# A change to a kernel

A Trainium2 kernel in raw Bass for eight cores. Each change is traced through the code before it is run; then its result is given, and at the end why.

## The inputs

From the reference program:

~~~python
D_MODEL = 1024
BATCH = 8
SEQ = 4096
DEPTH = 1
GRID_W = 64
CTX_LEN = 256
FOURIER_WIDTH = D_MODEL // 2
FOURIER_GROUPS = 4
FOURIER_GROUP_DIM = FOURIER_WIDTH // FOURIER_GROUPS
LRU_WIDTH = D_MODEL
LRU_HEADS = 8
LRU_HEAD_DIM = LRU_WIDTH // LRU_HEADS
LRU_CONV_W = 4
LRU_C = 8.0
N_DIR = 2
D_FF = 2816
N_MOD = 6
RMS_EPS = 1e-6
IN_WIDTH = FOURIER_WIDTH + 2 * LRU_WIDTH + 2 * D_MODEL
def setup_inputs(seed: int = 0) -> dict:
    key = jax.random.key(seed)
    ks = jax.random.split(key, 24)
    f32 = jnp.float32
    L, D, R, F = DEPTH, D_MODEL, LRU_WIDTH, FOURIER_WIDTH
    def nrm(k, shape, scale):
        return jax.random.normal(k, shape, f32) * scale
    a_target = jax.random.uniform(ks[12], (L, N_DIR, R), f32, 0.9, 0.999)
    sig = a_target ** (1.0 / LRU_C)
    lru_lambda = jnp.log(sig) - jnp.log1p(-sig)
    return {
        "x": nrm(ks[0], (BATCH, SEQ, D), 1.0),
        "c": nrm(ks[1], (BATCH, D), 1.0),
        "ctx": nrm(ks[2], (BATCH, CTX_LEN, D), 1.0),
        "c_ctx": nrm(ks[3], (D,), 1.0),
        "mod_w": nrm(ks[4], (L, D, N_MOD * D), 0.5 * D ** -0.5),
        "mod_b": nrm(ks[5], (L, N_MOD * D), 0.02),
        "norm1_g": 1.0 + nrm(ks[6], (L, D), 0.02),
        "norm2_g": 1.0 + nrm(ks[7], (L, D), 0.02),
        "w_in": nrm(ks[8], (L, D, IN_WIDTH), D ** -0.5),
        "lru_conv_w": nrm(ks[9], (L, LRU_CONV_W, R), LRU_CONV_W ** -0.5),
        "lru_conv_b": nrm(ks[10], (L, R), 0.02),
        "lru_ga_w": nrm(ks[11], (L, N_DIR, LRU_HEADS, LRU_HEAD_DIM, LRU_HEAD_DIM), LRU_HEAD_DIM ** -0.5),
        "lru_ga_b": nrm(ks[13], (L, N_DIR, R), 0.02),
        "lru_gx_w": nrm(ks[14], (L, N_DIR, LRU_HEADS, LRU_HEAD_DIM, LRU_HEAD_DIM), LRU_HEAD_DIM ** -0.5),
        "lru_gx_b": nrm(ks[15], (L, N_DIR, R), 0.02),
        "lru_lambda": lru_lambda,
        "w_fourier": nrm(ks[16], (L, F, D), F ** -0.5),
        "w_lru_out": nrm(ks[17], (L, R, D), R ** -0.5),
        "w_o": nrm(ks[18], (L, D, D), D ** -0.5),
        "ffn_w_up": nrm(ks[19], (L, D, 2 * D_FF), D ** -0.5),
        "ffn_conv_w": nrm(ks[20], (L, 3, 3, 2 * D_FF), 1.0 / 3.0),
        "ffn_conv_b": nrm(ks[21], (L, 2 * D_FF), 0.02),
        "ffn_w_down": nrm(ks[22], (L, D_FF, D), D_FF ** -0.5),
        "final_g": 1.0 + nrm(ks[23], (D,), 0.02),
    }
~~~

## The kernel

This version passes the check below. Parts that the changes do not touch are left out, as marked.

~~~python
import itertools
import numpy as np
import ml_dtypes
import concourse.bass as bass
import concourse.mybir as mybir
from concourse.bass_utils import run_bass_kernel_spmd
AF = mybir.ActivationFunctionType
ALU = mybir.AluOpType
F32 = mybir.dt.float32
BF16 = mybir.dt.bfloat16
SB_BASE = 16640
SB_END = 229344
NTOK = 4096
D = 1024
NCTX = 256
DFF = 2816
EPS = 1e-6
YSCALE = float(1.0 / np.sqrt(4096.0 * 128.0))
NB = 8
class Q:
    def __init__(self, e, passed):
        self.e = e
        self.passed = passed
    def wait_ge(self, sem, v):
        if v > 0 and self.passed.get(sem, 0) < v:
            self.passed[sem] = v
            self.e.wait_ge(SEM[sem], v + BASE.get(sem, 0))
SEM = {}
BASE = {}
COUNT = {}
def inc(name, n=1):
    COUNT[name] += n
    return SEM[name], n
def build_program():
    nc = bass.Bass("TRN2", target_bir_lowering=False)
    def din(name, shape, dt=F32):
        return nc.dram_tensor(name, list(shape), dt, kind="ExternalInput").ap()
# ... lines 38 to 66 left out
    out_d = nc.dram_tensor("out", [NTOK, D], F32, kind="ExternalOutput").ap()
    win_s = nc.dram_tensor("win_s", [18, 128, 2048], BF16, kind="Internal").ap()
    wf_s = nc.dram_tensor("wf_s", [4, 128, 1024], BF16, kind="Internal").ap()
    wr_s = nc.dram_tensor("wr_s", [4, 128, 2048], BF16, kind="Internal").ap()
    wo_s = nc.dram_tensor("wo_s", [4, 128, 2048], BF16, kind="Internal").ap()
    wu_s = nc.dram_tensor("wu_s", [22, 128, 2048], BF16, kind="Internal").ap()
    wd_s = nc.dram_tensor("wd_s", [2, 128, 22, 512], BF16, kind="Internal").ap()
    zf_s = nc.dram_tensor("zf_s", [NTOK, 512], BF16, kind="Internal").ap()
    y_s = nc.dram_tensor("y_s", [8, 128, 4, 512], BF16, kind="Internal").ap()
    gate_s = nc.dram_tensor("gate_s", [8, 8, 128, 2, 512], F32, kind="Internal").ap()
    r_s = nc.dram_tensor("r_s", [8, 128, 4096], BF16, kind="Internal").ap()
    h2_s = nc.dram_tensor("h2_s", [128, 8, 2112], BF16, kind="Internal").ap()
    z1_s = nc.dram_tensor("z1_s", [32, 128, 512], BF16, kind="Internal").ap()
    x1_s = nc.dram_tensor("x1_s", [NTOK, D], F32, kind="Internal").ap()
    ps = [nc.alloc_psum_tensor(f"ps{i}", [128, 512], F32) for i in range(8)]
    class Alloc:
        def __init__(self, off):
            self.off = off
        def __call__(self, name, shape, dtype):
            n = 2 if dtype == BF16 else 4
            for d in shape[1:]:
                n *= d
            off, self.off = self.off, self.off + (n + 63) // 64 * 64
            assert self.off <= SB_END, (name, self.off)
            return nc.alloc_sbuf_tensor_at(name, list(shape), dtype, offset=off)
# ... lines 92 to 102 left out
    lcw = sb("lcw", [128, 8, 4], F32)
    lcb = sb("lcb", [128, 8], F32)
    gab = sb("gab", [128, 2, 8], F32)
    gxb = sb("gxb", [128, 2, 8], F32)
# ... lines 107 to 109 left out
    FBQ = sb("FBQ", [128, 44, 4], F32)
    I32 = sb("I32", [128, 32], BF16)
    small = sb("small", [128, 64], F32)
    SEL = sb("SEL", [2, 128], F32)
    EPS_AP = sb("EPS_AP", [128, 1], F32)
    QUARTER = sb("QUARTER", [128, 1], F32)
    G2ROW = sb("G2ROW", [128, D], F32)
    FGROW = sb("FGROW", [128, D], F32)
# ... lines 118 to 120 left out
    GA = sb("GA", [128, 2048], BF16)
    GX = sb("GX", [128, 2048], BF16)
    DYN = (sb.off + 63) // 64 * 64
    HB = [Alloc(DYN + 8192 * i)(f"HB{i}", [128, 8, 512], BF16) for i in range(NB)]
    R_OFF = DYN + 65536
    al = Alloc(R_OFF)
    ZXH = al("ZXH", [128, 4100], BF16)
    late_off = al.off
    WLX = al("WLX", [128, 8, 128], BF16)
    WLY = al("WLY", [128, 8, 128], BF16)
    WLF = [al(f"WLF{i}", [128, 8, 128], BF16) for i in range(2)]
    WLR = [al(f"WLR{i}", [128, 8, 128], BF16) for i in range(2)]
    lru_off = al.off
    LU = al("LU", [128, 4096], F32)
    LUB = al("LUB", [128, 4096], BF16)
    LSET = [(al(f"LR{i}", [128, 1024], F32), al(f"LI{i}", [128, 1024], F32), al(f"LA{i}", [128, 1024], F32)) for i in range(2)]
    LDG = al("LDG", [128, 2, 4, 128], BF16)
    LCAR = al("LCAR", [128, 16], F32)
    GTL = al("GTL", [128, 4096], BF16)
    GR = [al(f"GR{i}", [128, 512], F32) for i in range(4)]
    y_off = al.off
    LH1 = al("LH1", [128, 4096], F32)
    LHB = al("LHB", [128, 1024], F32)
    LSET.append((al("LR2", [128, 1024], F32), al("LI2", [128, 1024], F32), al("LA2", [128, 1024], F32)))
    Y = Alloc(y_off)("Y", [128, 4, 4096], BF16)
# ... lines 146 to 149 left out
    def need(names, soft=False):
        for n in names.split():
            handle, total = free.pop() if free and not soft else (nc.alloc_semaphore(name=n), 0)
            SEM[n], BASE[n], COUNT[n] = handle, total, total
    def over(names):
        for n in names.split():
            free.append((SEM[n], COUNT[n]))
# ... lines 157 to 164 left out
                def _(e):
                    pe(Q(e, passed["pe"]))
            if act:
                @block.scalar
                def _(e):
                    act(Q(e, passed["act"]))
            if dve:
                @block.vector
                def _(e):
                    dve(Q(e, passed["dve"]))
            if pool:
                @block.gpsimd
                def _(e):
                    pool(Q(e, passed["pool"]))
            if sp:
                @block.sync
                def _(e):
                    sp(Q(e, passed["sp"]))
    def act_norm_stats(q, i, xt, junk):
        e, sc = q.e, small[:, (2 * i) % 64:(2 * i) % 64 + 2]
        e.activation(out=junk[:], in_=xt, func=AF.Square, accum_out=sc[:, 0:1]).then_inc(*inc("n_sum"))
        q.wait_ge("n_sum", i + 1)
        e.activation(out=sc[:, 1:2], in_=sc[:, 0:1], func=AF.Sqrt, bias=EPS_AP[:, 0:1], scale=1.0 / D).then_inc(*inc("n_rms"))
    def dve_norm_scale(q, i, xt, xs):
        e, sc = q.e, small[:, (2 * i) % 64:(2 * i) % 64 + 2]
        q.wait_ge("n_rms", i + 1)
        e.reciprocal(out=sc[:, 1:2], in_=sc[:, 1:2]).then_inc(*inc("n_rcp"))
        q.wait_ge("n_rcp", i + 1)
        q.wait_ge("n_tr", 2 * (i - 1))
        e.tensor_scalar(out=xs[i % 2][:], in0=xt, scalar1=sc[:, 1:2], scalar2=None, op0=ALU.mult).then_inc(*inc("n_xs"))
    def pe_norm_transpose(q, i, xs, banks, evicted):
        e = q.e
        q.wait_ge("n_xs", i + 1)
        for half in range(2):
            q.wait_ge("n_eva" if half == 0 else "n_evd", evicted)
            for c in range(4):
                kc = half * 4 + c
                ins = e.transpose(ps[banks[half]][:, c * 128:(c + 1) * 128], xs[i % 2][:, kc * 128:(kc + 1) * 128], identf[:])
            ins.then_inc(*inc("n_tr"))
    def act_norm_evict(q, i, scol, bcol, dst, bank):
        q.wait_ge("n_tr", 2 * i + 1)
        for kc in range(4):
            ins = q.e.activation(out=dst(kc), in_=ps[bank][:, kc * 128:(kc + 1) * 128], func=AF.Identity,
                                 bias=bcol[:, kc:kc + 1], scale=scol[:, kc:kc + 1])
        ins.then_inc(*inc("n_eva"))
    def dve_norm_evict(q, i, scol, bcol, dst, bank):
        q.wait_ge("n_tr", 2 * i + 2)
        for kc in range(4, 8):
            ins = q.e.tensor_scalar(out=dst(kc), in0=ps[bank][:, (kc - 4) * 128:(kc - 3) * 128], scalar1=scol[:, kc:kc + 1],
                                    scalar2=bcol[:, kc:kc + 1], op0=ALU.mult, op1=ALU.add)
        ins.then_inc(*inc("n_evd"))
    need("modin silu rowmm rowcp modmm mrow modtr modcp sel fgt lamt")
    al = Alloc(DYN)
    MW = al("MW", [128, 8, 6144], BF16)
    MROW = al("MROW", [2, 6144], F32)
    MBROW = al("MBROW", [2, 6144], F32)
    CV = al("CV", [128, 8, 2], F32)
    SCB = al("SCB", [128, 8, 2], BF16)
    FGT = al("FGT", [2, D], F32)
# ... lines 224 to 226 left out
    def sp_mod(q):
        e = q.e
        e.dma_start(out=CV[:], in_=cvec_d).then_inc(*inc("modin", 16))
        e.dma_start(out=MBROW[:], in_=modb_d).then_inc(*inc("modin", 16))
        for dst, src in ((identf, idf_d), (identb, idb_d), (cc, cc_d), (n1g, n1g_d), (n2g, n2g_d), (lcw, lcw_d), (lcb, lcb_d),
                         (gab, gab_d), (gxb, gxb_d), (cneg, lam_d), (I32, i32_d), (FBQ, fbq_d)):
            e.dma_start(out=dst[:], in_=src).then_inc(*inc("consts", 16))
        q.wait_ge("sel", 3)
        e.dma_start(out=FGT[0:1, :], in_=fg_d).then_inc(*inc("fgt", 16))
    def convert_win(e, m):
        k = 0 if m < 6 else 1 + (m - 6) // 4
        e.dma_start(out=win_s[m].rearrange("p (kc c) -> p kc c", c=256), in_=win_v[m]).then_inc(*inc(f"cv_win{k}", 16))
    def pool_mod(q):
        e = q.e
        for i in range(6):
            e.dma_start(out=MW[:, :, i * 1024:(i + 1) * 1024], in_=modw_v[:, :, i * 1024:(i + 1) * 1024]).then_inc(*inc(f"mw{i}", 16))
        e.dma_start(out=GA[:], in_=ga_d).then_inc(*inc("gates", 16))
        e.dma_start(out=GX[:], in_=gx_d).then_inc(*inc("gates", 16))
        for m in range(6):
            convert_win(e, m)
    def act_mod(q):
        e = q.e
        q.wait_ge("modin", 32)
        e.activation(out=SCB[:], in_=CV[:], func=AF.Silu).then_inc(*inc("silu"))
        for r, row in enumerate((G1ROW, G2ROW, FGROW)):
            for hc in range(2):
                q.wait_ge("rowmm", 2 * r + hc + 1)
                e.activation(out=row[:, hc * 512:(hc + 1) * 512], in_=ps[3 + hc][:], func=AF.Copy, scale=0.5 if r == 0 else 1.0).then_inc(*inc("rowcp"))
        q.wait_ge("consts", 192)
        e.activation(out=cneg[:], in_=cneg[:], func=AF.Exp, scale=-1.0).then_inc(*inc("lamt"))
        q.wait_ge("lamt", 1)
        e.activation(out=cneg[:], in_=cneg[:], func=AF.Ln, bias=1.0).then_inc(*inc("lamt"))
    def pe_mod(q):
        e = q.e
# ... lines 261 to 310 left out
    WA = al("WA", [128, 6, 8, 256], BF16)
    XA = [al(f"XA{i}", [128, 4, D], F32) for i in range(2)]
    JUNK = al("JUNK", [128, D], BF16)
    XS = [al(f"XS{i}", [128, D], F32) for i in range(2)]
    ZFO = [al(f"ZFO{i}", [128, 4, 512], BF16) for i in range(3)]
# ... lines 316 to 322 left out
    HLC = al("HLC", [128, 8, 256], BF16)
    ZXC = al("ZXC", [128, 8, 260], BF16)
    assert al.off <= R_OFF
    x_v = x_d.rearrange("(b j p) d -> b p j d", p=128, j=4)
    def ctx_dst(j):
        return lambda kc: HLC[:, kc, j * 128:(j + 1) * 128]
    def gate_slot(h):
        return h // 2, 4 + h // 2, slice((h % 2) * 256, (h % 2) * 256 + 256)
    def sp_ctx(q):
        e = q.e
        e.dma_start(out=XA[0][:, 0:2, :], in_=ctx_d.rearrange("(j p) d -> p j d", p=128)).then_inc(*inc("ctx", 16))
        e.dma_start(out=XA[1][:], in_=x_v[0]).then_inc(*inc("xa1", 16))
        q.wait_ge("cv_win0", 96)
        e.dma_start(out=WA[:].rearrange("p m kc c -> p m (kc c)"), in_=win_s[0:6].rearrange("m p f -> p m f")).then_inc(*inc("wa", 16))
# ... lines 337 to 359 left out
    def act_ctx(q):
# ... lines 361 to 369 left out
        for d in range(2):
            q.wait_ge("c_gmm", d + 1)
            q.wait_ge("c_h", 8 * d)
            for h in range(8):
                b_r, b_i, cs_ = gate_slot(h)
                e.activation(out=kR[:, h, :], in_=ps[b_r][:, cs_], func=AF.Tanh, bias=gab[:, d, h:h + 1], scale=0.5).then_inc(*inc("c_tanh"))
                e.activation(out=kI[:, h, :], in_=ps[b_i][:, cs_], func=AF.Tanh, bias=gxb[:, d, h:h + 1], scale=0.5).then_inc(*inc("c_tanh"))
            q.wait_ge("c_tanh", 16 * (d + 1))
            for h in range(8):
                e.activation(out=kA[:, h, :], in_=kR[:, h, :], func=AF.Exp, bias=cnegh[:, d, h:h + 1], scale=cnegh[:, d, h:h + 1]).then_inc(*inc("c_exp"))
            q.wait_ge("c_exp", 16 * d + 8)
            for h in range(8):
                e.activation(out=kR[:, h, :], in_=kR[:, h, :], func=AF.Exp, bias=cneg[:, d, h:h + 1], scale=cneg[:, d, h:h + 1]).then_inc(*inc("c_exp"))
            q.wait_ge("c_exp", 16 * d + 16)
            e.activation(out=kR[:], in_=kR[:], func=AF.Sqrt, bias=QUARTER[:, 0:1], scale=-0.25).then_inc(*inc("c_sq"))
    def dve_ctx(q):
        e = q.e
# ... lines 387 to 391 left out
        for k in range(4):
            q.wait_ge("c_u", 8 * k)
            for h in range(8):
                if k == 0:
                    ins = e.tensor_scalar(out=kU[:, h, :], in0=ZXC[:, h, 0:256], scalar1=lcw[:, h, 0:1], scalar2=lcb[:, h:h + 1], op0=ALU.mult, op1=ALU.add)
                else:
                    ins = e.scalar_tensor_tensor(out=kU[:, h, :], in0=ZXC[:, h, k:k + 256], scalar=lcw[:, h, k:k + 1], in1=kU[:, h, :], op0=ALU.mult, op1=ALU.add)
# ... lines 399 to 416 left out
    def pool_ctx(q):
        q.wait_ge("c_u", 32)
        q.e.tensor_copy(out=kUB[:], in_=kU[:]).then_inc(*inc("c_ub"))
# ... lines 420 to 422 left out
    N_A = 2
    NTILE = 32
    zf_v = zf_s.rearrange("(b j p) d -> b p j d", p=128, j=4)
    def a_dst(n):
        return lambda kc: HB[n // 4][:, kc, (n % 4) * 128:(n % 4 + 1) * 128]
    def a_in(n):
        return XA[(n // 4 + 1) % 2][:, n % 4, :]
    def a_banks(n):
        return (0, 1) if n % 2 == 0 else (2, 3)
    def sp_a(q):
        e = q.e
        def keep(blk):
            q.wait_ge("a_zfd", 4 * blk + 4)
            e.dma_start(out=zf_v[blk], in_=ZFO[blk % 3][:]).then_inc(*inc(f"zf_st{blk % 3}", 16))
# ... lines 437 to 446 left out
        def prepare(n):
            pe_norm_transpose(q, N_A + n, XS, a_banks(n), N_A + n - 1)
# ... lines 449 to 461 left out
    def act_a(q):
        def stats(n):
            q.wait_ge(f"xa{(n // 4 + 1) % 2}", 16 * (n // 8 + 1))
            act_norm_stats(q, N_A + n, a_in(n), JUNK)
        stats(0)
        for n in range(NTILE):
            if n + 1 < NTILE:
                stats(n + 1)
            act_norm_evict(q, N_A + n, S1[:, 0, :], B1[:, 0, :], a_dst(n), a_banks(n)[0])
    def dve_a(q):
        e = q.e
        def keep(n):
            q.wait_ge("a_zfmm", n + 1)
            q.wait_ge(f"zf_st{n // 4 % 3}", 16 * (n // 12))
            e.tensor_copy(out=ZFO[n // 4 % 3][:, n % 4, :], in_=ps[4 + n % 4][:]).then_inc(*inc("a_zfd"))
# ... lines 477 to 490 left out
    def pool_a(q):
        e = q.e
        e.memset(ZXH[:, 0:2], 0.0).then_inc(*inc("zxpad"))
        e.memset(ZXH[:, 4098:4100], 0.0).then_inc(*inc("zxpad"))
        for m in range(6, 18):
            convert_win(e, m)
# ... lines 497 to 501 left out
    ZZ = al("ZZ", [128, 32, 512], BF16)
    FT = al("FT", [128, 17, 512], BF16)
    FK = al("FK", [128, 128], BF16)
    PQB = [al(f"PQB{i}", [128, 2, 256], BF16) for i in range(2)]
    assert al.off <= y_off
    al = Alloc(lru_off)
    TIN = [al(f"TIN{i}", [128, 4, 512], BF16) for i in range(4)]
# ... lines 509 to 512 left out
    Y_V = [Y[:, g, :].rearrange("p (k r) -> p r k", r=32) for g in range(4)]
    units = [(0, 16)] + [(2 * i - 1, 2 * i) for i in range(1, 8)] + [(15,)]
    NEV = 4 * len(units)
    def cos_row(k1):
        return {0: 0, 16: 1}.get(k1, 2 * k1)
    def w_head(panel, h):
        return win_s[panel + h // 2].rearrange("p (kc c) -> p kc c", c=256)[:, :, (h % 2) * 128:(h % 2) * 128 + 128]
# ... lines 520 to 524 left out
        def tin(b):
            e.dma_start(out=TIN[b % 4][:], in_=zin_v[:, 4 * b:4 * b + 4, :]).then_inc(*inc(f"f_in{b % 4}", 16))
# ... lines 527 to 561 left out
        def spectrum(ev):
            u, g = ev // 4, ev % 4
            q.wait_ge("f_pq", ev - 3)
            for i, k1 in enumerate(units[u]):
                f = cos_row(k1)
                q.wait_ge(f"f_z{f // 8}", 16)
                o = ps[ev % 4][:, 256 * i:256 * i + 256]
                pair = k1 not in (0, 16)
                ins = e.matmul(o, lhsT=ZZ[:, f, g * 128:(g + 1) * 128], rhs=FT[:, k1, 0:256], start=True, stop=not pair)
                if pair:
                    ins = e.matmul(o, lhsT=ZZ[:, f + 1, g * 128:(g + 1) * 128], rhs=FT[:, k1, 256:512], start=False, stop=True)
            ins.then_inc(*inc("f_mm"))
# ... lines 574 to 601 left out
        def mirror(ev):
            u, g = ev // 4, ev % 4
            k1 = units[u][0]
            k = len(units[u])
            q.wait_ge("f_cc", ev + 1)
            src = ps[5 + 2 * (ev % 2)][:, 0:128 * k].rearrange("p (i c) -> p i c", c=128)
            dst = Y_V[g][:, 32 - k1 - k + 1:32 - k1 + 1, :][:, ::-1, ::-1]
            e.activation(out=dst, in_=src, func=AF.Copy, scale=YSCALE).then_inc(*inc("f_ya"))
# ... lines 610 to 635 left out
    def pool_f(q):
        e = q.e
        for m in range(4):
            e.dma_start(out=wf_s[m].rearrange("p (kc c) -> p kc c", c=256), in_=wf_v[m]).then_inc(*inc("cv_w3", 16))
        for m in range(4):
            e.dma_start(out=wr_s[m].rearrange("p (kc c) -> p kc c", c=256), in_=wr_v[m]).then_inc(*inc("cv_w3", 16))
        for m in range(4):
            e.dma_start(out=wo_s[m].rearrange("p (kc c) -> p kc c", c=1024), in_=wo_v[m]).then_inc(*inc("cv_w3", 16))
# ... lines 644 to 646 left out
    need("y_st wlx wly wlf0 wlf1 wlr0 wlr1 gst0 gst1 gst2 gst3 rst0 rst1 rst2 rst3 "
         "l_dg l_unit l_eva l_evd l_ub l_gmm l_tanh l_exp l_aa l_sq l_b l_bu l_h l_car l_hs l_ro")
    TH, TW, NH = 1024, 512, 4
    def dirs(h):
        return (0, 1) if h % 2 == 0 else (1, 0)
    def quarters(d):
        return list(range(NH)) if d == 0 else list(range(NH - 1, -1, -1))
    def conv_order(h):
        return list(range(NH)) if h == 0 else quarters(dirs(h - 1)[1])
    def segment(g):
        h, s = g // 8, g % 8
        di, oi = s // 4, s % 4
        d = dirs(h)[di]
        return h, di, d, oi, quarters(d)[oi]
    BESIDE = ("cv cv gf gr gf gr cv cv gf gr gf", "zx gf zx gr zx gr zx gf gr", "zx gr zx zx zx zy zy zy zy", "cv cv gf gr gf cv cv zy zy zy zy")
    SPLIT = (3, 5)
    unit_no, unit_evicted, unit_list = {}, [], {}
    done = {"l_eva": 0, "l_evd": 0}
    def plan(w, kinds):
        h, p = w // 4, w % 4
        out = []
        for kind in kinds.split():
            head = h + 1 if kind == "zx" or (kind == "cv" and p == 3) else h
            if head > 7:
                continue
            k = len([1 for key in unit_no if key[0] == kind and key[1] == head])
            unit_no[kind, head, k] = len(unit_evicted)
            who = "l_evd" if kind in ("cv", "zx") else "l_eva"
            done[who] += 1
            out.append((kind, head, k, len(unit_evicted)))
            unit_evicted.append((who, done[who]))
        unit_list[w] = out
    plan(-1, "cv cv cv cv")
    for w in range(32):
        plan(w, BESIDE[w % 4])
    gate_no = {}
    for w in range(32):
        for kind, head, k, u in unit_list[w]:
            if kind in ("gf", "gr"):
                gate_no[kind, head, k] = len(gate_no)
    def evicted(q, kind, head, k):
        q.wait_ge(*unit_evicted[unit_no[kind, head, k]])
    def computed(q, kind, head, k):
        q.wait_ge("l_unit", unit_no[kind, head, k] + 1)
    def cv_tile(head, k):
        return 2 * conv_order(head)[k // 2] + k % 2
    def zy_tile(head, k):
        return 2 * quarters(dirs(head)[1])[k // 2] + k % 2
    def pe_l(q):
        e = q.e
        q.wait_ge("gates", 32)
        q.wait_ge("zxpad", 2)
        def beside(kind, head, k, u):
            if u >= 4:
                q.wait_ge(*unit_evicted[u - 4])
            bank = ps[4 + u % 4]
            if kind == "cv":
                q.wait_ge("l_dg", head + 1)
                if head > 0:
                    evicted(q, "zx", head, 7)
                c0 = cv_tile(head, k) * TW
                for tap in range(4):
                    ins = e.matmul(bank[:], lhsT=LDG[:, head % 2, tap, :], rhs=ZXH[:, c0 + tap:c0 + tap + TW], start=tap == 0, stop=tap == 3)
                ins.then_inc(*inc("l_unit"))
                return
            if kind == "zx":
                q.wait_ge("wlx", 16 * head)
                w, tile = WLX, k
            elif kind == "zy":
                q.wait_ge("wly", 16 * (head + 1))
                w, tile = WLY, zy_tile(head, k)
            elif kind == "gf":
                q.wait_ge(f"wlf{head % 2}", 16 * (head // 2 + 1))
                w, tile = WLF[head % 2], k
            else:
                q.wait_ge(f"wlr{head % 2}", 16 * (head // 2 + 1))
                w, tile = WLR[head % 2], k
            for kc in range(8):
                ins = e.matmul(bank[:], lhsT=w[:, kc, :], rhs=HB[tile][:, kc, :], start=kc == 0, stop=kc == 7)
            ins.then_inc(*inc("l_unit"))
        def gate_step(n):
            h, di, d, oi, hf = segment(n // 2)
            gs = slice((d * 8 + h) * 128, (d * 8 + h + 1) * 128)
            c0 = hf * TH + (n % 2) * TW
            q.wait_ge("l_ub", 4 * h + conv_order(h).index(hf) + 1)
            b = 2 * (n % 2)
            q.wait_ge("l_tanh", 2 * (n - 2) + 1)
            e.matmul(ps[b][:], lhsT=GA[:, gs], rhs=LUB[:, c0:c0 + TW], start=True, stop=True).then_inc(*inc("l_gmm"))
            q.wait_ge("l_tanh", 2 * (n - 2) + 2)
            e.matmul(ps[b + 1][:], lhsT=GX[:, gs], rhs=LUB[:, c0:c0 + TW], start=True, stop=True).then_inc(*inc("l_gmm"))
        for unit in unit_list[-1]:
            beside(*unit)
        for w in range(32):
            units = unit_list[w]
            gate_step(4 * w)
            gate_step(4 * w + 1)
            for unit in units[:SPLIT[0]]:
# ... lines 744 to 750 left out
    def act_l(q):
        e = q.e
        def tanh_step(n):
            g = n // 2
            h, di, d, oi, hf = segment(g)
            r_, i_, a_ = LSET[g % 3]
            b = 2 * (n % 2)
            ts_ = slice((n % 2) * TW, (n % 2 + 1) * TW)
            q.wait_ge("l_h", g - 2)
            if g == 2:
                q.wait_ge("y_st", 64)
            q.wait_ge("l_gmm", 2 * n + 1)
            e.activation(out=r_[:, ts_], in_=ps[b][:], func=AF.Tanh, bias=gab[:, d, h:h + 1], scale=0.5).then_inc(*inc("l_tanh"))
            q.wait_ge("l_gmm", 2 * n + 2)
            e.activation(out=i_[:, ts_], in_=ps[b + 1][:], func=AF.Tanh, bias=gxb[:, d, h:h + 1], scale=0.5).then_inc(*inc("l_tanh"))
        def decay(g):
            h, di, d, oi, hf = segment(g)
            r_, i_, a_ = LSET[g % 3]
            q.wait_ge("l_tanh", 4 * g + 4)
            e.activation(out=a_[:], in_=r_[:], func=AF.Exp, bias=cnegh[:, d, h:h + 1], scale=cnegh[:, d, h:h + 1]).then_inc(*inc("l_exp"))
        def root(g):
            r_ = LSET[g % 3][0]
            q.wait_ge("l_aa", g + 1)
            e.activation(out=r_[:], in_=r_[:], func=AF.Sqrt, bias=QUARTER[:, 0:1], scale=-0.25).then_inc(*inc("l_sq"))
        def gate(kind, head, k, u):
            n = gate_no[kind, head, k]
            q.wait_ge("l_unit", u + 1)
            q.wait_ge(f"gst{n % 4}", 16 * (n // 4))
            e.activation(out=GR[n % 4][:], in_=ps[4 + u % 4][:], func=AF.Tanh, scale=0.5).then_inc(*inc("l_eva"))
        def gelu(head, k, u):
            q.wait_ge("l_unit", u + 1)
            for i in range(4):
                q.wait_ge(f"rst{i}", 16 * head)
            c0 = zy_tile(head, k) * TW
            e.activation(out=GTL[:, c0:c0 + TW], in_=ps[4 + u % 4][:], func=AF.Gelu_apprx_tanh).then_inc(*inc("l_eva"))
        for w in range(32):
            units = unit_list[w]
            tanh_step(4 * w)
            tanh_step(4 * w + 1)
            decay(2 * w)
            for kind, head, k, u in units[:SPLIT[0]]:
                if kind in ("gf", "gr"):
                    gate(kind, head, k, u)
            tanh_step(4 * w + 2)
            for kind, head, k, u in units[SPLIT[0]:SPLIT[1]]:
                if kind in ("gf", "gr"):
                    gate(kind, head, k, u)
            tanh_step(4 * w + 3)
            decay(2 * w + 1)
            for kind, head, k, u in units[SPLIT[1]:]:
                if kind in ("gf", "gr"):
                    gate(kind, head, k, u)
            root(2 * w)
            root(2 * w + 1)
            for kind, head, k, u in units:
                if kind == "zy":
                    gelu(head, k, u)
    def dve_l(q):
        e = q.e
        def keep(kind, head, k, u):
            q.wait_ge("l_unit", u + 1)
            if kind == "zx":
                e.tensor_copy(out=ZXH[:, 2 + k * TW:2 + (k + 1) * TW], in_=ps[4 + u % 4][:]).then_inc(*inc("l_evd"))
                return
            ti = cv_tile(head, k)
            if head > 0:
                q.wait_ge("l_bu", 8 * (head - 1) + 4 + k // 2 + 1)
                q.wait_ge("l_ub", 4 * head)
            e.tensor_scalar(out=LU[:, ti * TW:(ti + 1) * TW], in0=ps[4 + u % 4][:], scalar1=lcb[:, head:head + 1], scalar2=None,
                            op0=ALU.add).then_inc(*inc("l_evd"))
        def square(g):
            r_, i_, a_ = LSET[g % 3]
            q.wait_ge("l_exp", g + 1)
            e.tensor_tensor(out=r_[:], in0=a_[:], in1=a_[:], op=ALU.mult).then_inc(*inc("l_aa"))
        def drive(g):
            h, di, d, oi, hf = segment(g)
            r_, i_, a_ = LSET[g % 3]
            q.wait_ge("l_sq", g + 1)
            e.scalar_tensor_tensor(out=i_[:], in0=i_[:], scalar=1.0, in1=r_[:], op0=ALU.add, op1=ALU.mult).then_inc(*inc("l_b"))
            q.wait_ge("l_b", g + 1)
            pos = conv_order(h).index(hf)
            evicted(q, "cv", h, 2 * pos + 1)
            e.tensor_tensor(out=i_[:], in0=i_[:], in1=LU[:, hf * TH:(hf + 1) * TH], op=ALU.mult).then_inc(*inc("l_bu"))
        def scan(g):
            h, di, d, oi, hf = segment(g)
            r_, i_, a_ = LSET[g % 3]
            t0 = hf * TH
            q.wait_ge("l_bu", g + 1)
            out = LH1[:, t0:t0 + TH] if di == 0 else LHB[:]
            if oi == 0:
                init = H0[:, d, h:h + 1]
            elif di == 0:
                init = LH1[:, t0 - 1:t0] if d == 0 else LH1[:, t0 + TH:t0 + TH + 1]
            else:
                init = LCAR[:, 0:1]
# ... lines 846 to 860 left out
        def both(g):
            h, di, d, oi, hf = segment(g)
            if di == 0:
                return
            t0 = hf * TH
            q.wait_ge("l_h", g + 1)
            if oi < NH - 1:
                edge = LHB[:, TH - 1:TH] if d == 0 else LHB[:, 0:1]
                e.tensor_copy(out=LCAR[:, 0:1], in_=edge).then_inc(*inc("l_car"))
            e.tensor_tensor(out=LH1[:, t0:t0 + TH], in0=LH1[:, t0:t0 + TH], in1=LHB[:], op=ALU.add).then_inc(*inc("l_hs"))
        for unit in unit_list[-1]:
            keep(*unit)
        for w in range(33):
            units = [u for u in unit_list[w] if u[0] in ("cv", "zx")] if w < 32 else []
            if w > 0:
                drive(2 * w - 2)
# ... lines 877 to 886 left out
                keep(*unit)
            if w < 32:
                square(2 * w + 1)
            if w > 0:
                both(2 * w - 1)
    def pool_l(q):
        e = q.e
        def diag(h):
            if h >= 2:
                computed(q, "cv", h - 2, 7)
            e.tensor_tensor(out=LDG[:, h % 2], in0=identb[:].unsqueeze(1).broadcast_to([128, 4, 128]),
                            in1=lcw[:, h, :].unsqueeze(2).broadcast_to([128, 4, 128]), op=ALU.mult).then_inc(*inc("l_dg"))
        def cast(h, pos):
            hf = conv_order(h)[pos]
            evicted(q, "cv", h, 2 * pos + 1)
            if h > 0:
                q.wait_ge("l_gmm", 4 * (8 * (h - 1) + 4 + pos) + 4)
            e.tensor_copy(out=LUB[:, hf * TH:(hf + 1) * TH], in_=LU[:, hf * TH:(hf + 1) * TH]).then_inc(*inc("l_ub"))
        def product(h, oi):
            hf = quarters(dirs(h)[1])[oi]
            t0 = hf * TH
            evicted(q, "zy", h, 2 * oi + 1)
            q.wait_ge("l_hs", 4 * h + oi + 1)
            e.tensor_tensor(out=GTL[:, t0:t0 + TH], in0=GTL[:, t0:t0 + TH], in1=LH1[:, t0:t0 + TH], op=ALU.mult).then_inc(*inc("l_ro"))
        def convert(n):
            if n < 22:
                e.dma_start(out=wu_s[n].rearrange("p (kc c) -> p kc c", c=256), in_=wu_v[n]).then_inc(*inc("cv_wu", 16))
            elif n < 44:
                hc, m = (n - 22) // 11, (n - 22) % 11
                e.dma_start(out=wd_s[hc][:, 2 * m:2 * m + 2, :], in_=wd_v[hc][:, 2 * m:2 * m + 2, :]).then_inc(*inc("cv_wd", 16))
        diag(0)
        cast(0, 0)
        cast(0, 1)
        for w in range(33):
            h, p = w // 4, w % 4
            if p == 0:
                for pos in (2, 3):
                    if h < 8:
                        cast(h, pos)
                    if h > 0:
                        product(h - 1, pos)
            if p == 1 and h + 1 < 8:
                diag(h + 1)
            if p == 3:
                for pos in (0, 1):
                    if h + 1 < 8:
                        cast(h + 1, pos)
                    product(h, pos)
            convert(2 * w)
            convert(2 * w + 1)
    def sp_l(q):
        e = q.e
        def gate_weights(h):
            if h >= 2:
                computed(q, "gf", h - 2, 7)
                computed(q, "gr", h - 2, 7)
            e.dma_start(out=WLF[h % 2][:], in_=w_head(10, h)).then_inc(*inc(f"wlf{h % 2}", 16))
            e.dma_start(out=WLR[h % 2][:], in_=w_head(14, h)).then_inc(*inc(f"wlr{h % 2}", 16))
        def gelu_weights(h):
            if h > 0:
                computed(q, "zy", h - 1, 7)
            e.dma_start(out=WLY[:], in_=w_head(6, h)).then_inc(*inc("wly", 16))
        def x_weights(h):
            if h > 1:
                computed(q, "zx", h - 1, 7)
            e.dma_start(out=WLX[:], in_=w_head(2, h)).then_inc(*inc("wlx", 16))
        def result(h, oi):
            hf = quarters(dirs(h)[1])[oi]
            q.wait_ge("l_ro", 4 * h + oi + 1)
            e.dma_start(out=r_s[h][:, hf * TH:(hf + 1) * TH], in_=GTL[:, hf * TH:(hf + 1) * TH]).then_inc(*inc(f"rst{oi}", 16))
        for i in range(1, 4):
            q.wait_ge(f"cv_win{i}", 64)
        gate_weights(0)
        for g in range(4):
            e.dma_start(out=y_s.rearrange("b p g c -> g p b c")[g], in_=Y[:, g, :].rearrange("p (b c) -> p b c", c=512)).then_inc(*inc("y_st", 16))
        x_weights(1)
        gelu_weights(0)
        for w in range(32):
            h, p = w // 4, w % 4
            if p == 0 and h + 1 < 8:
                gate_weights(h + 1)
            for kind, head, k, u in unit_list[w]:
                if kind in ("gf", "gr"):
                    n = gate_no[kind, head, k]
                    evicted(q, kind, head, k)
                    e.dma_start(out=gate_s[k, head][:, 0 if kind == "gf" else 1, :], in_=GR[n % 4][:]).then_inc(*inc(f"gst{n % 4}", 16))
            if p == 0 and h > 0:
                result(h - 1, 2)
                result(h - 1, 3)
            if p == 2 and h + 2 < 8:
                x_weights(h + 2)
            if p == 3:
                if h + 1 < 8:
                    gelu_weights(h + 1)
                result(h, 0)
                result(h, 1)
        result(7, 2)
        result(7, 3)
        for i in range(4):
            q.wait_ge(f"gst{i}", 16 * 32)
            q.wait_ge(f"rst{i}", 16 * 8)
    stage(pe_l, act_l, dve_l, pool_l, sp_l)
    over("y_st wlx wly wlf0 wlf1 wlr0 wlr1 gst0 gst1 gst2 gst3 rst0 rst1 rst2 rst3 "
         "l_dg l_unit l_eva l_evd l_ub l_gmm l_tanh l_exp l_aa l_sq l_b l_bu l_h l_car l_hs l_ro")
    need("wf_in wr_in0 wr_in1 wr_in2 wr_in3 wo_in yb0 yb1 rb0 rb1 gg0 gg1 gg2 gg3 xq0 xq1 xq2 xq3 xq4 xq5 "
         "b_mm b_gt b_mg b_omm b_og b_x1 b_sum b_rms b_rcp b_xs b_tr b_ev")
# ... lines 993 to 995 left out
    WF = al("WF", [128, 4, 4, 256], BF16)
    WR = al("WR", [128, 4, 8, 256], BF16)
    WO = al("WO", [128, 8, 1024], BF16)
    YB = [al(f"YB{i}", [128, 4, 512], BF16) for i in range(2)]
    RB = [al(f"RB{i}", [128, 8, 512], BF16) for i in range(2)]
    GG = [al(f"GG{i}", [128, 2, 512], F32) for i in range(4)]
    XQ = [al(f"XQ{i}", [128, D], F32) for i in range(6)]
    MG = [Alloc(ga_off)("MG0", [128, 8, 512], BF16), al("MG1", [128, 8, 512], BF16)]
    GT = [al(f"GT{i}", [128, 512], F32) for i in range(2)]
    XSB = [al(f"XSB{i}", [128, D], F32) for i in range(2)]
    JUNKB = al("JUNKB", [128, D], BF16)
    HST = [al(f"HST{i}", [128, 8, 4, 128], BF16) for i in range(2)]
    HAL = al("HAL", [128, 8, 64], BF16)
    x_q = x_d.rearrange("(q p) d -> q p d", p=128)
    x1_q = x1_s.rearrange("(rp cp i j) d -> i rp cp j d", rp=2, cp=2, i=32)
    NSTEP = 8 * NB
    def b_scratch(n):
        return small[:, (2 * n) % 64:(2 * n) % 64 + 2]
    def sp_b(q):
        e = q.e
        def rows_y(blk):
            if blk >= 2:
                q.wait_ge("b_mm", 16 * (blk - 1))
            e.dma_start(out=YB[blk % 2][:], in_=y_s[blk]).then_inc(*inc(f"yb{blk % 2}", 16))
        def rows_r(blk):
            if blk >= 2:
                q.wait_ge("b_mm", 16 * (blk - 1))
            e.dma_start(out=RB[blk % 2][:], in_=r_s.rearrange("h p (b c) -> b p h c", c=512)[blk]).then_inc(*inc(f"rb{blk % 2}", 16))
        def gates(t):
            if t >= 4:
                q.wait_ge("b_mg", t - 3)
            e.dma_start(out=GG[t % 4][:], in_=gate_s[t // 8, t % 8]).then_inc(*inc(f"gg{t % 4}", 16))
        def tokens(n):
            if n >= 6:
                q.wait_ge(f"x1st{n % 6}", 64 * (n // 6))
                q.wait_ge("b_xs", n - 5)
            e.dma_start(out=XQ[n % 6][:], in_=x_q[n]).then_inc(*inc(f"xq{n % 6}", 16))
# ... lines 1033 to 1085 left out
    def act_b(q):
        e = q.e
        def stats(n):
            sc = b_scratch(n)
            q.wait_ge("b_x1", 2 * n + 2)
            e.activation(out=JUNKB[:], in_=XQ[n % 6][:], func=AF.Square, accum_out=sc[:, 0:1]).then_inc(*inc("b_sum"))
            q.wait_ge("b_sum", n + 1)
            e.activation(out=sc[:, 1:2], in_=sc[:, 0:1], func=AF.Sqrt, bias=EPS_AP[:, 0:1], scale=1.0 / D).then_inc(*inc("b_rms"))
        def rows(n):
            for half in range(2):
# ... lines 1096 to 1098 left out
                for c in range(4):
# ... lines 1100 to 1107 left out
                    if n == 15:
                        e.activation(out=HAL[:, kc, :].rearrange("p (c j) -> p c j", c=2), in_=pairs[:, 1], func=AF.Identity, bias=bc, scale=sc)
                    if n == 16:
                        e.activation(out=H2[:, kc, 2048:2112].rearrange("p (c j) -> p c j", c=2), in_=pairs[:, 0], func=AF.Identity, bias=bc, scale=sc)
                    ins = e.activation(out=dst, in_=pairs, func=AF.Identity, bias=bc, scale=sc)
                ins.then_inc(*inc("b_ev"))
        e.dma_start(out=WF[:].rearrange("p m kc c -> p m (kc c)"), in_=wf_s.rearrange("m p f -> p m f")).then_inc(*inc("wf_in", 16))
# ... lines 1115 to 1156 left out
        def store(n):
            q.wait_ge("b_x1", 2 * n + 2)
            for rp in range(2):
                for cp in range(2):
                    e.dma_start(out=x1_q[n, rp, cp], in_=XQ[n % 6][64 * rp + cp:64 * rp + 64:2, :]).then_inc(*inc(f"x1st{n % 6}", 64 // 4))
        def later_rows(blk):
            q.wait_ge("b_ev", 2 * (4 * blk + 4))
            for p in range(4):
                c0 = 512 * p + 128 * (blk - 4)
                e.dma_start(out=h2_s[:, :, c0:c0 + 128], in_=HST[blk % 2][:, :, p, :]).then_inc(*inc(f"hst{blk % 2}", 16))
# ... lines 1167 to 1182 left out
    PL = 17 * 33
    RGP = 4
    need("h2_in w0 w1 w2 w3 w4 w5 w6 w7 u_pad u_mm u_act u_dve u_dma v_dg v_mm v_gelu v_p p_dma0 p_dma1 d_mm d_og d_x1 o_sum o_rms o_rcp o_out")
    al = Alloc(g_off)
    DG = [al(f"DG{i}", [128, 64, 32], BF16) for i in range(3)]
    assert al.off <= DYN
    al = Alloc(h2_end)
    FCQ = al("FCQ", [128, 44, 64], BF16)
    PB = al("PB", [128, 22, 2048], BF16)
    U = al("U", [128, 2, 4, PL], BF16)
    RG = [al(f"rgn{i}", [128, 2048], BF16) for i in range(RGP)]
    WUP = [t[:].rearrange("p (kc c) -> p kc c", c=256) for t in RG]
    dn_off = al.off
    UT = [al(f"UT{i}", [128, 2, 4, PL], BF16) for i in range(2)]
    P = [al(f"P{i}", [128, 4, 512], BF16) for i in range(2)]
    GTG = [al(f"GTG{i}", [128, 512], F32) for i in range(2)]
    dn_end = al.off
    al = Alloc(dn_off)
    XR = [al(f"XR{i}", [128, D], F32) for i in range(5)]
    JUNKN = al("JUNKN", [128, D], BF16)
    DT = [al(f"DT{i}", [128, 512], F32) for i in range(2)]
    WDH = [al("wdh0", [128, 4, 512], BF16)]
    al = Alloc(g_off)
    WDH += [al(f"wdh{i}", [128, 4, 512], BF16) for i in range(1, 4)]
    WDP = [t[:].rearrange("p (kc c) -> p kc c", c=512) for t in RG] + WDH
    SOUT = small
    def x1_rows(half, n):
        q_, iq = n // 4, n % 4
        return q_ * 1024 + (16 * half + 4 * iq) * 32
    out_v = out_d.rearrange("(i rp j cp) d -> rp cp i j d", rp=2, j=32, cp=2)
    def down_banks(u):
        return [4 * (u % 2) + j for j in range(4)]
    def u_use(s, k):
        return 9 * s + k
    def u_done(q, use):
        if use >= 0:
            if use % 2 == 0:
                q.wait_ge("u_act", use // 2 + 1)
            else:
                q.wait_ge("u_dve", (use + 1) // 2)
    def u_evict(q, s, k, copy):
        half = s // 22
        use = u_use(s, k)
        bank = ps[use % 4]
# ... lines 1227 to 1242 left out
    def place(key, slot, used):
        slot_fills[slot] += 1
        panel_at[key] = (slot, 16 * slot_fills[slot])
        panel_after[key] = slot_user[slot]
        slot_user[slot] = used
# ... lines 1248 to 1255 left out
        def up_panel(half, cp, wi):
            slot, _ = panel_at["up", half, cp, wi]
            after = panel_after["up", half, cp, wi]
            if after:
                q.wait_ge(*after)
            if half == 0:
                q.wait_ge("cv_wu", 352)
            e.dma_start(out=RG[slot][:], in_=wu_s[wi * 11 + cp]).then_inc(*inc(f"w{slot}", 16))
        def down_panel(half, u, g):
            nc_ = min(4, 22 - 4 * g)
            slot, _ = panel_at["down", half, u, g]
            after = panel_after["down", half, u, g]
            if after:
                q.wait_ge(*after)
            if slot >= 4:
                q.wait_ge("v_mm", 176 * (half + 1))
                q.wait_ge("v_p", 88 * (half + 1))
            q.wait_ge("cv_wd", 352)
            e.dma_start(out=WDP[slot][:, 0:nc_, :], in_=wd_s[u % 2][:, 4 * g:4 * g + nc_, :]).then_inc(*inc(f"w{slot}", 16))
        def turn_u(s):
            for k in range(9):
                u_done(q, u_use(s, k))
            q.wait_ge("v_mm", 8 * (s - 1))
            if s == 22:
                down_over(q)
            for g in range(4):
                for p in range(4):
                    e.dma_start(out=UT[s % 2][32 * p:32 * p + 32, :, g, :], in_=U[32 * g:32 * g + 32, :, p, :]).then_inc(*inc("u_dma", 16))
        def turn_p(s):
            c = s % 22
            q.wait_ge("v_p", 4 * s + 4)
            if c == 0:
                q.wait_ge("d_mm", 176 * (s // 22))
            for g in range(4):
                for p in range(4):
                    e.dma_start(out=PB[32 * g:32 * g + 32, c, 512 * p:512 * p + 512], in_=P[s % 2][32 * p:32 * p + 32, g, :]).then_inc(*inc(f"p_dma{s % 2}", 16))
# ... lines 1292 to 1311 left out
    def pe_g(q):
# ... lines 1313 to 1352 left out
        def down(half, u):
# ... lines 1354 to 1359 left out
            for c in range(22):
                if u == 0 and c == 21:
                    q.wait_ge("p_dma1", 256 * 11 * (half + 1))
                elif u == 0 and c == 1:
                    q.wait_ge("p_dma1", 256 * (11 * (half + 1) - 1))
                slot, full = panel_at["down", half, u, c // 4]
# ... lines 1366 to 1378 left out
    def out_tile(half, j):
        return 16 * half + j
    def down_over(q):
        q.wait_ge("o_out", 16)
        for i in range(5):
            q.wait_ge(f"os{i}", 64 * len([t for t in range(16) if t % 5 == i]))
    def act_g(q):
        e = q.e
        def copy(dst, src):
            return e.activation(out=dst, in_=src, func=AF.Copy)
        def ends(half, u):
            for j in range(4):
                t = out_tile(half, 4 * (u // 2) + j)
                sc = SOUT[:, 32 + (2 * t) % 32:32 + (2 * t) % 32 + 2]
                q.wait_ge("d_x1", 4 * (8 * half + u) + j + 1)
                q.wait_ge("o_out", t - 8)
                e.activation(out=JUNKN[:], in_=XR[t % 5][:], func=AF.Square, accum_out=sc[:, 0:1]).then_inc(*inc("o_sum"))
                q.wait_ge("o_sum", t + 1)
                e.activation(out=sc[:, 1:2], in_=sc[:, 0:1], func=AF.Sqrt, bias=EPS_AP[:, 0:1], scale=1.0 / D).then_inc(*inc("o_rms"))
        for half in range(2):
            for c in range(23):
# ... lines 1400 to 1404 left out
                if c > 0:
                    s -= 1
                    for g in range(4):
# ... lines 1408 to 1410 left out
                        if s == 22:
                            down_over(q)
                        e.activation(out=GTG[n % 2][:], in_=ps[4 + 2 * (g % 2)][:], func=AF.Gelu_apprx_tanh, bias=FBQ[:, s % 22, g:g + 1]).then_inc(*inc("v_gelu"))
            if half == 0:
                for u in range(2, 8, 2):
# ... lines 1416 to 1422 left out
        def copy(dst, src):
            return e.tensor_copy(out=dst, in_=src)
        def residual(half, u):
            hc = u % 2
            hs = slice(hc * 512, (hc + 1) * 512)
            for j in range(4):
                o = 4 * (8 * half + u) + j
                t = out_tile(half, 4 * (u // 2) + j)
                q.wait_ge("d_mm", 22 * (8 * half + u) + 22)
                q.wait_ge("d_x1", o - 1)
                e.tensor_tensor(out=DT[o % 2][:], in0=ps[down_banks(u)[j]][:], in1=G2ROW[:, hs], op=ALU.mult).then_inc(*inc("d_og"))
                q.wait_ge("d_og", o + 1)
                q.wait_ge(f"xr{t % 5}", 16 * (t // 5 + 1))
                e.tensor_tensor(out=XR[t % 5][:, hs], in0=XR[t % 5][:, hs], in1=DT[o % 2][:], op=ALU.add).then_inc(*inc("d_x1"))
        def ends(half, u):
            for j in range(4):
                t = out_tile(half, 4 * (u // 2) + j)
                rc = SOUT[:, 32 + (2 * t) % 32 + 1:32 + (2 * t) % 32 + 2]
                q.wait_ge("o_rms", t + 1)
                e.reciprocal(out=rc, in_=rc).then_inc(*inc("o_rcp"))
                q.wait_ge("o_rcp", t + 1)
                e.scalar_tensor_tensor(out=XR[t % 5][:], in0=XR[t % 5][:], scalar=rc, in1=FGROW[:], op0=ALU.mult, op1=ALU.mult).then_inc(*inc("o_out"))
# ... lines 1445 to 1475 left out
        def diag(s, wi):
            d = 2 * s + wi
            q.wait_ge("v_mm", 8 * ((d - 3) // 2) + (7 if d % 2 == 1 else 8))
            e.tensor_tensor(out=DG[d % 3][:], in0=I32[:].unsqueeze(1).broadcast_to([128, 64, 32]),
                            in1=FCQ[:, 2 * (s % 22) + wi, :].unsqueeze(2).broadcast_to([128, 64, 32]), op=ALU.mult).then_inc(*inc("v_dg"))
        def residual_in(half, j):
            t = out_tile(half, j)
            if t >= 5:
                q.wait_ge(f"os{t % 5}", 64 * (t // 5))
            r0 = x1_rows(half, j)
            e.dma_start(out=XR[t % 5][:], in_=x1_s[r0:r0 + 128, :]).then_inc(*inc(f"xr{t % 5}", 16))
        def result(half, j):
            t = out_tile(half, j)
            ch, iq = j // 4, j % 4
            q.wait_ge("o_out", t + 1)
            for i in range(4):
                e.dma_start(out=out_v[ch // 2, ch % 2, 16 * half + 4 * iq + i], in_=XR[t % 5][32 * i:32 * i + 32, :]).then_inc(*inc(f"os{t % 5}", 16))
# ... lines 1493 to 1521 left out
_CONSTS = {}
def _consts():
# ... lines 1524 to 1534 left out
    C, S = np.cos(ang), np.sin(ang)
# ... lines 1536 to 1541 left out
    _CONSTS["i32"] = np.tile(np.eye(32, dtype=np.float32), (4, 1)).astype(bf)
    return _CONSTS
def _patch_taps(w):
    w = w.reshape(3, 3, 2, 22, 4, 32)
    t = np.zeros((2, 2, 32, 22, 2, 4, 2, 2, 2, 2), np.float32)
    for pr, pc, a, b, ro, co in itertools.product(range(2), repeat=6):
        dr, dc = 2 * a - 1 + pr - ro, 2 * b - 1 + pc - co
        if abs(dr) <= 1 and abs(dc) <= 1:
            t[pr, pc, :, :, :, :, a, b, ro, co] = w[dr + 1, dc + 1].transpose(3, 1, 0, 2)
    return np.ascontiguousarray(t.reshape(128, 44, 64))
def make_in_maps(x, c, ctx, c_ctx, mod_w, mod_b, norm1_g, norm2_g, w_in, lru_conv_w, lru_conv_b,
# ... lines 1553 to 1555 left out
    K = _consts()
    col8 = lambda v: f(np.asarray(v).reshape(8, 128).T)
    p28 = lambda v: f(np.asarray(v).reshape(2, 8, 128).transpose(2, 0, 1))
    shared = {
        "mod_w": f(mod_w[0]),
        "mod_b2": f(np.tile(np.asarray(mod_b[0]).reshape(1, -1), (2, 1))),
# ... lines 1562 to 1572 left out
        "fbq": f(np.tile(np.asarray(ffn_conv_b[0]).reshape(44, 4, 32).transpose(2, 0, 1), (4, 1, 1))),
# ... lines 1574 to 1589 left out
_NC = {}
def kernel(**inputs):
    if "nc" not in _NC:
        _NC["nc"] = build_program()
    in_maps = make_in_maps(**inputs)
    res = run_bass_kernel_spmd(_NC["nc"], in_maps, core_ids=list(range(8)))
    out = np.stack([np.asarray(r["out"]) for r in res.results], axis=0)
    return out.astype(np.float32)
~~~

## The check

Each version is built for the chip and then run in the instruction-level simulator with its race detector on. The run must end, and the outputs must be finite and agree with the reference within bounds. A version can fail by a data race, a semaphore race, a deadlock, NaN or inf, wrong values, a read of memory that it has not written, or a refusal by the build. The simulator fills memory that was never written with NaN and refuses most reads of bytes that still belong to an earlier tile.

## Change 1, to the kernel above

~~~diff
--- before.py
+++ after.py
@@ -684,6 +684,7 @@
         for kind, head, k, u in unit_list[w]:
             if kind in ("gf", "gr"):
                 gate_no[kind, head, k] = len(gate_no)
+    cast_no = {unit_no["cv", head, k]: 8 * head + k for head in range(8) for k in range(8)}
     def evicted(q, kind, head, k):
         q.wait_ge(*unit_evicted[unit_no[kind, head, k]])
     def computed(q, kind, head, k):
@@ -699,6 +700,8 @@
         def beside(kind, head, k, u):
             if u >= 4:
                 q.wait_ge(*unit_evicted[u - 4])
+                if u - 4 in cast_no:
+                    q.wait_ge("l_ub", cast_no[u - 4] + 1)
             bank = ps[4 + u % 4]
             if kind == "cv":
                 q.wait_ge("l_dg", head + 1)
@@ -728,7 +731,7 @@
             h, di, d, oi, hf = segment(n // 2)
             gs = slice((d * 8 + h) * 128, (d * 8 + h + 1) * 128)
             c0 = hf * TH + (n % 2) * TW
-            q.wait_ge("l_ub", 4 * h + conv_order(h).index(hf) + 1)
+            q.wait_ge("l_ub", 8 * h + 2 * conv_order(h).index(hf) + 2)
             b = 2 * (n % 2)
             q.wait_ge("l_tanh", 2 * (n - 2) + 1)
             e.matmul(ps[b][:], lhsT=GA[:, gs], rhs=LUB[:, c0:c0 + TW], start=True, stop=True).then_inc(*inc("l_gmm"))
@@ -783,22 +786,36 @@
                 q.wait_ge(f"rst{i}", 16 * head)
             c0 = zy_tile(head, k) * TW
             e.activation(out=GTL[:, c0:c0 + TW], in_=ps[4 + u % 4][:], func=AF.Gelu_apprx_tanh).then_inc(*inc("l_eva"))
+        def cast(head, k, u):
+            ti = cv_tile(head, k)
+            q.wait_ge("l_unit", u + 1)
+            if head > 0:
+                q.wait_ge("l_gmm", 4 * (8 * (head - 1) + 4 + k // 2) + 4)
+            e.activation(out=LUB[:, ti * TW:(ti + 1) * TW], in_=ps[4 + u % 4][:], func=AF.Identity, bias=lcb[:, head:head + 1]).then_inc(*inc("l_ub"))
+        for kind, head, k, u in unit_list[-1]:
+            cast(head, k, u)
         for w in range(32):
             units = unit_list[w]
             tanh_step(4 * w)
             tanh_step(4 * w + 1)
             decay(2 * w)
             for kind, head, k, u in units[:SPLIT[0]]:
-                if kind in ("gf", "gr"):
+                if kind == "cv":
+                    cast(head, k, u)
+                elif kind in ("gf", "gr"):
                     gate(kind, head, k, u)
             tanh_step(4 * w + 2)
             for kind, head, k, u in units[SPLIT[0]:SPLIT[1]]:
-                if kind in ("gf", "gr"):
+                if kind == "cv":
+                    cast(head, k, u)
+                elif kind in ("gf", "gr"):
                     gate(kind, head, k, u)
             tanh_step(4 * w + 3)
             decay(2 * w + 1)
             for kind, head, k, u in units[SPLIT[1]:]:
-                if kind in ("gf", "gr"):
+                if kind == "cv":
+                    cast(head, k, u)
+                elif kind in ("gf", "gr"):
                     gate(kind, head, k, u)
             root(2 * w)
             root(2 * w + 1)
@@ -815,7 +832,6 @@
             ti = cv_tile(head, k)
             if head > 0:
                 q.wait_ge("l_bu", 8 * (head - 1) + 4 + k // 2 + 1)
-                q.wait_ge("l_ub", 4 * head)
             e.tensor_scalar(out=LU[:, ti * TW:(ti + 1) * TW], in0=ps[4 + u % 4][:], scalar1=lcb[:, head:head + 1], scalar2=None,
                             op0=ALU.add).then_inc(*inc("l_evd"))
         def square(g):
@@ -896,12 +912,6 @@
                 computed(q, "cv", h - 2, 7)
             e.tensor_tensor(out=LDG[:, h % 2], in0=identb[:].unsqueeze(1).broadcast_to([128, 4, 128]),
                             in1=lcw[:, h, :].unsqueeze(2).broadcast_to([128, 4, 128]), op=ALU.mult).then_inc(*inc("l_dg"))
-        def cast(h, pos):
-            hf = conv_order(h)[pos]
-            evicted(q, "cv", h, 2 * pos + 1)
-            if h > 0:
-                q.wait_ge("l_gmm", 4 * (8 * (h - 1) + 4 + pos) + 4)
-            e.tensor_copy(out=LUB[:, hf * TH:(hf + 1) * TH], in_=LU[:, hf * TH:(hf + 1) * TH]).then_inc(*inc("l_ub"))
         def product(h, oi):
             hf = quarters(dirs(h)[1])[oi]
             t0 = hf * TH
@@ -915,23 +925,17 @@
                 hc, m = (n - 22) // 11, (n - 22) % 11
                 e.dma_start(out=wd_s[hc][:, 2 * m:2 * m + 2, :], in_=wd_v[hc][:, 2 * m:2 * m + 2, :]).then_inc(*inc("cv_wd", 16))
         diag(0)
-        cast(0, 0)
-        cast(0, 1)
         for w in range(33):
             h, p = w // 4, w % 4
             if p == 0:
-                for pos in (2, 3):
-                    if h < 8:
-                        cast(h, pos)
-                    if h > 0:
-                        product(h - 1, pos)
+                if h > 0:
+                    product(h - 1, 2)
+                    product(h - 1, 3)
             if p == 1 and h + 1 < 8:
                 diag(h + 1)
             if p == 3:
-                for pos in (0, 1):
-                    if h + 1 < 8:
-                        cast(h + 1, pos)
-                    product(h, pos)
+                product(h, 0)
+                product(h, 1)
             convert(2 * w)
             convert(2 * w + 1)
     def sp_l(q):
~~~

### Trace

1. The hunks, in order.
   - `cast_no` maps each cv unit to `8 * head + k`.
   - `beside` on PE gains a wait on `l_ub` when unit u-4 is a cv unit (banks ps[4..7]).
   - `gate_step` changes its `l_ub` target to `8 * h + 2 * pos + 2`.
   - `act_l` gains `cast`, which reads ps[4 + u % 4], writes a 512-column piece of LUB and increments `l_ub`. It is called before the loop and in the three unit slices.
   - `keep` on DVE loses its wait on `l_ub`.
   - Pool loses `cast` and its calls; the `product` calls are regrouped.

2. Does every key of `cast_no` exist? `plan(-1)` gives head 0 k=0..3, and w=0 gives k=4..7. At w=3 the kind cv uses head h+1=1 and gives k=0..3; w=4 gives k=4..7. At w=31 head 8 is skipped. There are 8 units for each of 8 heads, 64 in all, so each lookup has an entry.

3. Do the new `l_ub` numbers match? ACT issues casts in unit order, so cast (head, k) brings the count to 8*head + k + 1. Position 0 of head 0 needs k=0,1: target 2. Position 3 of head 0 needs k=6,7: target 8. Head 4, position 1: 32+2+2=36, reached by k=3. Head 7, position 3: 56+6+2=64, the final count. `beside` waits for `cast_no[u - 4] + 1`, which is exactly that cast. ACT alone increments `l_ub`, and the printed code has no old-scale waiter left. The counts agree.

4. Can LUB be overwritten while PE still reads it? The cast waits `l_gmm` for `4 * (8 * (head - 1) + 4 + k // 2) + 4`. Each n adds 2 to `l_gmm`, and segment g has n=2g and 2g+1, so its end is 4g+4. For head 1, k=0 this is segment 4: 20. `conv_order(1)` is `quarters(dirs(0)[1])`, the backward order, so position 0 is quarter 3, which segment 4 reads last. For head 7, k=7, segment 55 gives 224. The TensorE page of the Trainium skill has matmuls complete in program order, so both the GA and GX reads are over. Closed by that wait.

5. Can removing `q.wait_ge("l_ub", 4 * head)` expose LU? It protected LU from Pool's old `tensor_copy`. The new cast reads PSUM, not LU. The printed remaining reader of LU is `drive`, and `keep` still waits `l_bu` for `8 * (head - 1) + 4 + k // 2 + 1`. LU is safe. Pool's removed waits on cv eviction and `l_gmm` served only LUB; `product` keeps its waits on the zy eviction and `l_hs`, and `diag` keeps `computed(q, "cv", h - 2, 7)`.

6. Can PE and ACT block each other? The middle of `pe_l`'s loop is partly left out; the printed head is gate steps 4w and 4w+1, then `units[:SPLIT[0]]`. Before the loop, four cv units fill ps[4..7] and ACT casts them first, so `l_ub` reaches 4. At w=0, gate steps 0 and 1 need 2, and unit 4 (cv k=4) waits for cast 0. Those waits are met. At w=3 the list is cv cv gf gr gf cv cv zy zy zy zy. The cast of head 1, k=0 needs segment 4, computed at w=2; k=2 needs segment 5, also w=2. The zy unit at index 9 waits for the cast at index 5, which ACT issues before the roots and gelus. At w=4, k=4..7 need segments 6 and 7, of w=3. At w=28, head 7's k=4..7 need segments 54 and 55, of w=27. No cycle appears in the printed lines.

7. Is the new operand legal and initialized? ACT may read fp32 PSUM and write bf16 SBUF. `lcb[:, head:head + 1]` is a [128,1] bias loaded under `consts`, whose full count 192 ACT awaits in `act_mod`. `AF.Identity` with a bias is already used in `act_norm_evict`. The value is PSUM plus lcb rounded to bf16, as before through fp32 LU. No new tensor takes space.

8. Does the added reader conflict inside the bank? ACT's cast does `q.wait_ge("l_unit", u + 1)` and then reads `in_=ps[4 + u % 4][:]`. DVE's `keep` does `q.wait_ge("l_unit", u + 1)` and then reads `in0=ps[4 + u % 4][:]`. For u=0 both are released by `l_unit`=1 and both read all 128 partitions and all 512 columns of ps4. ACT's head-0 cast has no other wait, nor does `keep` for head 0. Next, u=1 on ps5 needs `l_unit`=2 on both sides.

9. Does any line order those two reads? ACT has no wait on `l_evd` in the printed `act_l`, and DVE's `l_ub` wait was removed. The waits for heads above 0 are `l_gmm` on ACT and `l_bu` on DVE; neither comes from the other reader of that unit. PE's two waits keep the next write off both readers but do not separate the readers from each other. So on u=0..3 ACT and DVE may start together, and each read lasts hundreds of cycles.

10. Is a pair of reads harmless? The Trainium skill's PSUM page says no: two engines on one bank and quadrant at the same time raise PSUM_COLLISION, with a ScalarE read against a VectorE read named among the measured pairs, and wrong data returned. The kernel's printed evictions stay apart: `act_norm_evict` takes `a_banks(n)[0]` while DVE takes the other bank, and before the change each unit's bank had one evicting engine. The change breaks that separation for all 64 cv units.

11. Weighing. The count, LUB, LU and deadlock suspicions close on quoted waits. What remains is the simultaneous ACT and DVE read of ps[4 + u % 4], met first at u=0 in the prelude before the first wave. Whether the simulator's detector counts two unordered reads as a bank conflict is not shown, which leaves real room for a pass. The forecast is a PSUM bank conflict between the cast and `keep`.

Verdict before the run: it fails with a data race (chance of passing: 42 in 100).

### Result

The version failed with a data race.

~~~text
PsumBankConflict: PSUM bank conflict (core 0): DVE READ(ps4) and the earlier Activation READ(ps4) both use PSUM bank 4, partitions 0-31, and nothing orders them: the earlier instruction is Activation instruction #376 and engine DVE is only synchronized with Activation instructions through #375.
Prior Instruction I-6441 : ACT Activation out=[dt.bfloat16@LUB_87_set:[[4096, 128], [1, 512]]] in=[dt.float32@ps4_set:[[512, 128], [1, 512]], dt.float32@lcb_54_set:[[8, 128], [1, 1]], 1, 0] func=ActivationFunctionType.Identity  update:S[sel]++1
Current Instruction I-7937 : DVE TensorScalarPtr out=[dt.float32@LU_86_set:[[4096, 128], [1, 512]]] in=[dt.float32@ps4_set:[[512, 128], [1, 512]], dt.float32@lcb_54_set:[[8, 128], [1, 1]]] op0=AluOpType.add reverse0=False op1=AluOpType.bypass reverse1=False apply_transpose=False is_tensor_scalar_addr=False is_scalar_tensor_tensor=False is_tensor_tensor_scan=False negate_second_output=False  update:S[fgt]++1
~~~

## Trying a fix

Steps 8 to 10 found this fault. The earlier reader, Activation #376, is the head-0 `cast`; the DVE reader is `keep`. ACT is known to DVE only through #375. Every cv unit needs one reader to wait for the other; ACT should wait, because `keep` precedes the printed `square(2 * w + 1)`.

~~~diff
--- before.py
+++ after.py
@@ -792,4 +792,5 @@
             if head > 0:
                 q.wait_ge("l_gmm", 4 * (8 * (head - 1) + 4 + k // 2) + 4)
+            evicted(q, "cv", head, k)
             e.activation(out=LUB[:, ti * TW:(ti + 1) * TW], in_=ps[4 + u % 4][:], func=AF.Identity, bias=lcb[:, head:head + 1]).then_inc(*inc("l_ub"))
         for kind, head, k, u in unit_list[-1]:
~~~

Each cast now starts after the `l_evd` increment of its own unit, so the two reads of one bank are ordered for all 64 cv units, and PE still waits for both. No count or space changes. The new risk is a deadlock: `keep` needs `l_bu` from drives whose roots ACT issued one wave earlier, and `square(2 * w)` needs a decay that ACT issues before its casts. The DVE lines left out are the remaining doubt. Chance of passing: 88 in 100.

The patched version passed the check.

The run confirms that the added wait orders the two reads and builds no deadlock; the patched version was not run on a chip. It cures the fault. Besides ending the overlap of the two reads, it makes each cast wait for what `keep` waits for, which for heads above 0 includes `l_bu`. PE's `l_evd` wait for a cv unit and the cast's own `l_unit` wait are now implied. "The head-0 `cast`" is likely: the message prints no head. That `keep` stands early enough in DVE's wave rested partly on left-out lines.

## Why change 1 failed

The rule comes from the message and from the Trainium skill's PSUM page: two engines on one bank and quadrant must be ordered, reads included. Before the change each cv bank had one evicting engine, and Pool's cast read LU in SBUF. A chip would be harmed if the reads overlap: the page reports PSUM_COLLISION and wrong data for a ScalarE read with a VectorE read.

The trace in hindsight. Steps 8 to 10 decided it and hold. Step 11 left open whether the checker counts two unordered reads; the message settles that it does. Step 6 rested partly on the left-out middle of `pe_l`; the patched version bears out the absence of a deadlock only with its own added wait. The `l_ub` wait on PE from step 3 is still needed there, since `l_evd` now comes before the cast.

To carry over. When a change lets a second engine evict a PSUM bank that another engine already reads, check that a wait, or a chain of waits, orders the two readers against each other; waits that only hold back the next TensorE write do not order them.
